# A change to a kernel

A Trainium2 kernel in raw Bass. Each change is traced through the code before it is run; then its result is given, and at the end why.

## The inputs

From the reference program:

~~~python
D_MODEL = 1024
BATCH = 1
SEQ = 256
DEPTH = 2
CTX_LEN = 256
GRID_W = 64
EPS = 1e-6
A_WIDTH = D_MODEL // 4
A_HEADS = 4
A_HEAD_DIM = A_WIDTH // A_HEADS
CHUNK = 128
B_WIDTH = D_MODEL // 2
B_HEADS = 4
B_V_DIM = B_WIDTH // B_HEADS
B_QK_DIM = B_V_DIM // 2
ROPE_AXIS_DIM = B_QK_DIM // 2
ROPE_THETA = 10000.0
Q_BLOCK = 128
C_WIDTH = D_MODEL // 4
C_CONV = 31
MIX_WIDTH = A_WIDTH + B_WIDTH + C_WIDTH
QK_COLS = B_HEADS * 2 * B_QK_DIM
COL_A = 0
COL_Q = COL_A + 2 * A_WIDTH
COL_K = COL_Q + QK_COLS
COL_V = COL_K + QK_COLS
COL_C = COL_V + B_WIDTH
IN_COLS = COL_C + 2 * C_WIDTH
D_FF = ((8 * D_MODEL // 3 + 127) // 128) * 128
FFN_CONV = 3
F32 = jnp.float32
CHUNK_2 = 64
HEAD_DIM = 64
ROT_DIM = HEAD_DIM // 4
ROPE_THETA_2 = 500000.0
N_HEADS_A = 6
N_HEADS_B = 5
N_HEADS_C = 5
WIDTH_A = N_HEADS_A * HEAD_DIM
WIDTH_B = N_HEADS_B * HEAD_DIM
WIDTH_C = N_HEADS_C * HEAD_DIM
MIX_WIDTH_2 = WIDTH_A + WIDTH_B + WIDTH_C
IDX_HEADS = 8
IDX_DIM = 64
TOPK_MAX = 256
def setup_inputs(seed=0):
    out = dict(first_inputs(seed))
    for name, value in second_inputs(seed + 1).items():
        if name != "x":
            out[name + "_2"] = value
    return out
def setup_inputs(seed=0):
    import zlib
    import numpy as np
    out = dict(_drawn_inputs(seed))
    spreads = {}
    factors = {'ln_v_g': 3.315,
     'ln_v_b': 7.24,
     'b_s': 7.297,
     'q_norm_g': 5.54,
     'k_norm_g': 5.204,
     'conv_b': 8.0,
     'ln_c_g': 4.159,
     'ln_c_b': 8.0,
     'ffn_conv_b': 4.86,
     'ada_b_2': 5.612,
     'norm1_g_2': 5.146,
     'rel_bias_2': 4.992,
     'norm2_g_2': 3.903}
    for name, (base, spread) in spreads.items():
        noise = np.random.default_rng([zlib.crc32(name.encode()), seed]).standard_normal(out[name].shape)
        drawn = base * np.exp(spread * noise) if base else spread * noise
        out[name] = __import__('jax').numpy.asarray(drawn.astype(out[name].dtype))
    for name, factor in factors.items():
        out[name] = (out[name] * factor).astype(out[name].dtype)
    return out
~~~

## The kernel

This version passes the check below. Parts that the changes do not touch are left out, as marked.

~~~python
import math
import numpy as np
import concourse.bass as bass
from concourse import mybir
from concourse.alu_op_type import AluOpType as ALU
F32 = mybir.dt.float32
I32 = mybir.dt.int32
ACT = mybir.ActivationFunctionType
AX = mybir.AxisListType.X
P = 128
D = 1024
KT = D // P
T = 256
TT = T // P
EPS = 1e-6
DEPTH = 2
FF = 2816
HT = FF // P
H1, V1 = 4, 128
QK1 = 64
TAPS = 31
HALO = TAPS // 2
NT2 = 6 * D // P
CHUNK = 4096
MODCHUNK = 2048
MODS_PER_LAYER = 6 * D // 256
NHA, NHB, NHC = 6, 5, 5
HD = 64
IDX_H = 8
TOPK = 64
VW = HD * (NHA + NHB + NHC)
FILL, TAKEN, TAKEN_UNDER = -3.0e38, -3.3e38, -3.2e38
MASKED = -1.0e30
ARENA = 12704
def columns(*parts):
    at, out = 0, {}
    for name, n in parts:
        out[name] = at
        at += n
    return out, at
C1, N1 = columns(("norm1", KT), ("norm2", KT), ("qg", 1), ("kg", 1), ("subg", 1), ("conv_b", 2),
                 ("lnc_g", 2), ("lnc_b", 2), ("fw", 3 * HT), ("fb", HT), ("conv_w", 2 * TAPS),
                 ("lnv_g", 256), ("lnv_b", 256), ("lam", 4 * QK1), ("b_s", 2 * P), ("w_sT", 4 * P))
B2_TILES = 21
C2, N2 = columns(("norm1", KT), ("norm2", KT), ("bin", B2_TILES), ("bgate", 3 * KT), ("bf", 1),
                 ("bv", VW), ("bwi", IDX_H), ("rel", NHB * T))
CC, NC = columns(("ident", P), ("ones", P), ("half", P), ("rot1", P), ("rot2", P), ("cos1", T),
# ... lines 48 to 50 left out
    def __init__(self):
        self.per_turn, self.released = {}, {}
class Token:
    def __init__(self, sem, count, loops):
        self.sem, self.count, self.loops = sem, count, loops
class Sem:
    def __init__(self, prog, name):
        self.prog, self.name, self.h, self.count = prog, name, prog.nc.alloc_semaphore(name), 0
        prog.sems.append(self)
    def add(self, n):
        self.count += n
        return Token(self, self.count, tuple(self.prog.loops))
    def now(self):
        return self.add(0)
TILE_CHUNKS = [("ki", "qi0", "qi1", "qi2"), ("qi3", "kb0", "kb1", "kc0"), ("kc1", "kbc4", "qb0", "qb1"),
               ("qc0", "qc1", "qbc4", "ka0"), ("ka1", "ka2", "qa0", "qa1"), ("qa2",)]
class Loop:
    def __init__(self, number, turns):
        self.number, self.turns, self.it, self.open = number, turns, None, True
class Prog:
    def __init__(self, nc, plan, final):
        self.nc, self.plan, self.final = nc, plan, final
        self.loops, self.sems, self.n_loops = [], [], 0
    def value(self, token, turns_back=0):
        v = token.count
        for loop in token.loops:
# ... lines 77 to 101 left out
class Engine:
    CREDIT = 2048
    def __init__(self, prog, name, e):
        self.prog, self.e, self.sem, self.seen = prog, e, Sem(prog, "steps_" + name), {}
        e.sem_inc(self.sem.h, self.CREDIT)
        self.sem.count = self.CREDIT
    def wait(self, *tokens):
        for t in tokens:
            key = (t.sem.name, t.loops)
            if t.loops == tuple(self.prog.loops) and self.seen.get(key, 0) >= t.count:
                continue
            self.e.wait_ge(t.sem.h, self.prog.value(t))
            if t.loops == tuple(self.prog.loops):
                self.seen[key] = t.count
    def did(self, instruction):
        instruction.then_inc(self.sem.h, 1)
        return self.sem.add(1)
    def dma(self, out, in_, sem):
        self.e.dma_start(out, in_).then_inc(sem.h, 16)
        return sem.add(16)
class Slot:
    def __init__(self, prog, name, ap, free=()):
        self.prog, self.name, self.ap, self.free, self.home = prog, name, ap, list(free), ()
        self.turns, self.held = None, False
    def claim(self, engine):
        engine.wait(*self.free)
        if self.prog.loops and self.home != tuple(self.prog.loops):
            for t in self.prog.plan.released.get((self.prog.loops[-1].number, self.name), []):
                sem = next(s for s in self.prog.sems if s.name == t[0])
                token = Token(sem, t[1], tuple(self.prog.loops))
                engine.e.wait_ge(sem.h, self.prog.value(token, turns_back=1))
        return self.ap
    def release(self, *tokens):
        self.free, self.home = list(tokens), tuple(self.prog.loops)
        if self.held:
            self.held = False
            self.turns.idle.append(self)
        if self.prog.loops and not self.prog.final:
            self.prog.plan.released[(self.prog.loops[-1].number, self.name)] = [
                (t.sem.name, t.count) for t in tokens]
class Turns:
    def __init__(self, slots):
        self.slots, self.idle = slots, list(slots)
        for s in slots:
            s.turns = self
    def next(self):
        s = self.idle.pop(0)
        s.held = True
        return s
def interleave(*tasks, beside=()):
    for _ in together(*tasks):
        for b in beside:
            next(b, None)
def together(*tasks):
    tasks = list(tasks)
    while tasks:
        for t in list(tasks):
            if next(t, "done") == "done":
                tasks.remove(t)
        yield
def abreast(width, tasks):
    waiting, running = list(tasks), []
    while waiting or running:
        while waiting and len(running) < width:
            running.append(waiting.pop(0))
        for t in list(running):
            if next(t, "done") == "done":
                running.remove(t)
        yield
def in_turn(*tasks):
    for t in tasks:
        yield from t
def build(nc, a, plan, final):
    g = Prog(nc, plan, final)
    PE, ACTE, V, POOL, SP = (Engine(g, n, e) for n, e in (
        ("pe", nc.tensor), ("act", nc.scalar), ("dve", nc.vector), ("pool", nc.gpsimd), ("sp", nc.sync)))
    A = ACTE
    def sb(name, *shape):
        return nc.alloc_sbuf_tensor("sb_" + name, [P, *shape], F32)
    ring = Turns([Slot(g, f"ring{i}", sb(f"ring{i}", CHUNK)) for i in range(2)])
    ring_full = [Sem(g, f"weights_landed{i}") for i in range(2)]
    modring = Turns([Slot(g, f"modring{i}", sb(f"modring{i}", MODCHUNK)) for i in range(2)])
    mod_full = [Sem(g, f"mod_weights_landed{i}") for i in range(2)]
    param_full = Sem(g, "params_landed")
    setup_full = Sem(g, "setup_landed")
    out_full = Sem(g, "out_landed")
    x = sb("x", KT, 2 * T)
    h = sb("h", KT, 2 * T)
    mix = sb("mix", KT, 2 * T)
    h_slot, mix_slot = Slot(g, "h", h), Slot(g, "mix", mix)
    arena = sb("arena", ARENA)
    arena_slot = Slot(g, "arena", arena)
    const = sb("const", NC)
    params = [sb(f"params{i}", max(N1, N2)) for i in range(2)]
    mods = sb("mods", 4 * NT2, 2)
    acoef = sb("acoef", 2, KT)
    acoef_slot = Slot(g, "acoef", acoef)
    tmps = Turns([Slot(g, f"tmp{i}", sb(f"tmp{i}", 2 * T)) for i in range(8)])
    cols = Turns([Slot(g, f"cols{i}", sb(f"cols{i}", 16)) for i in range(16)])
    probs_t = Turns([Slot(g, f"probsT{i}", sb(f"probsT{i}", 4, T)) for i in range(2)])
    psum = nc.alloc_psum_tensor("psum", [P, 8, 512], F32)
    banks = Turns([Slot(g, f"bank{i}", psum[:, i, :]) for i in range(7)])
    mod_bank = Slot(g, "mod_bank", psum[:, 7, :])
    cos2, sin2 = sb("cos2", T), sb("sin2", T)
    def C(name, n):
        return const[:, CC[name]:CC[name] + n]
    ident, ones, half = C("ident", P), C("ones", P), C("half", P)
    eps = C("eps", 1)
    SP.dma(const[:], a["const"], setup_full)
    SP.dma(x[:, :, 0:T], a["x"], setup_full)
    s_x = SP.dma(x[:, :, T:2 * T], a["ctx"], setup_full)
    for e in (PE, A, V, POOL):
        e.wait(s_x)
    stream = {"main": 0}
    def load_chunk(index=None, src=None, width=CHUNK):
        slot = ring.next()
        n = ring.slots.index(slot)
        slot.claim(SP)
        if src is None:
            src = a["w_main"][bass.ds(index, 1)].rearrange("a p n -> p (a n)")
        return slot, SP.dma(slot.ap[:, 0:width], src, ring_full[n])
    def next_chunk():
        i = stream["main"]
        stream["main"] += 1
        return load_chunk(i)
    def btile(w, rhs, col, width=512, m=P, kts=KT, n=T, ready=None, pause=KT):
        bank = banks.next()
        bank.claim(PE)
        for k in range(kts):
            if ready is not None:
                PE.wait(ready[k])
            i = nc.tensor.matmul(bank.ap[0:m, 0:n], w[:, k * width + col:k * width + col + m],
                                 rhs[:, k, 0:n], start=k == 0, stop=k == kts - 1)
            if k % pause == pause - 1 and k < kts - 1:
                yield
        return bank, PE.did(i)
    def atile(w, lhs, tok0, col, ncols, width=512, pause=KT):
        bank = banks.next()
        bank.claim(PE)
        for k in range(KT):
            i = nc.tensor.matmul(bank.ap[:, 0:ncols], lhs[:, k, tok0:tok0 + P],
                                 w[:, k * width + col:k * width + col + ncols],
                                 start=k == 0, stop=k == KT - 1)
            if k % pause == pause - 1 and k < KT - 1:
                yield
        return bank, PE.did(i)
# ... lines 248 to 250 left out
    turn_cols = sb("turn_cols", 11, KT)
    for turn in range(11):
        v = 0 if turn < 4 else 2
        t_turn = V.did(nc.vector.tensor_copy(turn_cols[:, turn, :], c_cols[:, v * KT:(v + 1) * KT]))
    acc = Turns([Slot(g, f"modacc{i}", sb(f"modacc{i}", 256)) for i in range(4)])
    mods_done = [None]
    def load_mod_chunk(j):
        slot = modring.next()
        slot.claim(POOL)
        return slot, POOL.dma(slot.ap[:], a["w_mod"][bass.ds(j, 1)].rearrange("a p n -> p (a n)"),
                              mod_full[modring.slots.index(slot)])
    def mod_out(j, vectors, t_sum):
        V.wait(t_sum)
        for v in range(vectors):
            t_mod = V.did(nc.vector.tensor_tensor(
                mods[:, bass.ds(j * 2, 2), v], mod_bank.ap[:, 2 * v:2 * v + 2],
                const[:, bass.ds(j * 2 + CC["b_mod"], 2)], ALU.add))
        mod_bank.release(t_mod)
        mods_done[0] = t_mod
    def mod_task(j, vectors):
        slot, landed = load_mod_chunk(j)
        V.wait(landed, t_turn)
        accs = [acc.next() for _ in vectors]
        last = [None] * len(vectors)
        for ac in accs:
            ac.claim(V)
        for k in range(KT):
            for v, cv in enumerate(vectors):
                w = slot.ap[:, k * 256:(k + 1) * 256]
                if k == 0:
                    last[v] = V.did(nc.vector.tensor_scalar(accs[v].ap[:], w, cv[:, k:k + 1], None, ALU.mult))
                else:
                    V.wait(last[v])
                    last[v] = V.did(nc.vector.scalar_tensor_tensor(
                        accs[v].ap[:], w, cv[:, k:k + 1], accs[v].ap[:], ALU.mult, ALU.add))
            if k < KT - 1:
                yield
        slot.release(last[-1])
        yield
        mod_bank.claim(PE)
        for v, ac in enumerate(accs):
            PE.wait(last[v])
            for t in range(2):
                i = nc.tensor.matmul(mod_bank.ap[:, 2 * v + t:2 * v + t + 1], ac.ap[:, t * P:(t + 1) * P],
                                     ones[:, 0:1], start=True, stop=True)
            t_sum = PE.did(i)
            ac.release(t_sum)
        mod_out(j, len(vectors), t_sum)
        yield
    def mod_direct(j):
        slot, landed = load_mod_chunk(j)
        PE.wait(landed, t_c)
        mod_bank.claim(PE)
        both = c_cols[:, 0:2 * KT].rearrange("p (v k) -> p k v", v=2)
        for t in range(2):
            for k in range(KT):
                i = nc.tensor.matmul(mod_bank.ap[:, 0:4].rearrange("p (v t) -> p t v", t=2)[:, t, :],
                                     slot.ap[:, k * 256 + t * P:k * 256 + (t + 1) * P], both[:, k, :],
                                     start=k == 0, stop=k == KT - 1)
            yield
        t_sum = PE.did(i)
        slot.release(t_sum)
        mod_out(j, 2, t_sum)
    lat_c, ctx_c, c2 = (c_cols[:, v * KT:(v + 1) * KT] for v in range(3))
    def mod(layer, which, k, v):
        t = layer * NT2 + which * KT + k
        return mods[:, t, v:v + 1]
    def rstd_of(bank, token, n, scale, tmp=None):
        s = tmp or tmps.next()
        s.claim(A)
        A.wait(token)
        t = A.did(nc.scalar.activation(s.ap[:, 0:n], bank.ap[:, 0:n], ACT.Sqrt, bias=eps, scale=scale))
        bank.release(t)
        V.wait(t)
        return s, V.did(nc.vector.reciprocal(s.ap[:, 0:n], s.ap[:, 0:n]))
    def sum_squares(src, tiles, n, sum_matrix=None, after=()):
        bank = banks.next()
        bank.claim(PE)
        for k in range(tiles):
            sq = tmps.next()
            sq.claim(A)
            A.wait(*after)
            t = A.did(nc.scalar.activation(sq.ap[:, 0:n], src(k), ACT.Square))
            PE.wait(t)
            t = PE.did(nc.tensor.matmul(bank.ap[:, 0:n], sum_matrix if sum_matrix is not None else ones,
                                        sq.ap[:, 0:n], start=k == 0, stop=k == tiles - 1))
            sq.release(t)
        return bank, t
    sqacc = arena[:, ARENA - 2 * T:ARENA]
    def add_squares(k, n, t_x, first=False):
        V.wait(t_x)
        xs = x[:, bass.ds(k, 1), 0:n].rearrange("p a n -> p (a n)")
        if first:
            return V.did(nc.vector.tensor_tensor(sqacc[:, 0:n], xs, xs, ALU.mult))
        sq = tmps.next()
        sq.claim(V)
        t = V.did(nc.vector.tensor_tensor(sq.ap[:, 0:n], xs, xs, ALU.mult))
        V.wait(t)
        t = V.did(nc.vector.tensor_tensor(sqacc[:, 0:n], sqacc[:, 0:n], sq.ap[:, 0:n], ALU.add))
        sq.release(t)
        return t
    def x_rstd(n, t_sq):
        bank = banks.next()
        bank.claim(PE)
        PE.wait(t_sq)
        t = PE.did(nc.tensor.matmul(bank.ap[:, 0:n], ones, sqacc[:, 0:n], start=True, stop=True))
        return rstd_of(bank, t, n, 1.0 / D)
    def norm_modulated(layer, norm_g, scale_v, shift_v, n, rs, t_r):
        V.wait(mods_done[0])
        A.wait(mods_done[0])
        acoef_slot.claim(V)
        for v in range(n // T):
            base = layer * NT2 + scale_v * KT
            t_a = V.did(nc.vector.scalar_tensor_tensor(
                acoef[:, v, :], mods[:, base:base + KT, v], 1.0, norm_g, ALU.add, ALU.mult))
        V.wait(t_a, t_r)
        h_slot.claim(V)
        ready = []
        for k in range(KT):
            for v in range(n // T):
                seg = slice(v * T, (v + 1) * T)
                t = V.did(nc.vector.scalar_tensor_tensor(
                    h[:, k, seg], x[:, k, seg], acoef[:, v, k:k + 1], rs.ap[:, seg], ALU.mult, ALU.mult))
                A.wait(t)
                t_h = A.did(nc.scalar.activation(h[:, k, seg], h[:, k, seg], ACT.Identity,
                                                 bias=mod(layer, shift_v, k, v)))
            ready.append(t_h)
        rs.release(t)
        acoef_slot.release(t)
        return ready
    def residual(bank, token, k, gate, n):
        V.wait(token)
        for v in range(n // T):
            seg = slice(v * T, (v + 1) * T)
            xs = x[:, bass.ds(k, 1), seg].rearrange("p a n -> p (a n)")
            t = V.did(nc.vector.scalar_tensor_tensor(xs, bank.ap[:, seg], gate(v), xs, ALU.mult, ALU.add))
        bank.release(t)
        return t
    def project_residual(layer, which, n, src, ready):
        V.wait(mods_done[0])
        for c in range(2):
            slot, landed = next_chunk()
            PE.wait(landed)
            for i in range(4):
                k = c * 4 + i
                bank, t_pe = yield from btile(slot.ap, src, i * P, n=n, ready=ready)
                t = residual(bank, t_pe, k, lambda v: mod(layer, which, k, v), n)
                t = add_squares(k, n, t, first=k == 0)
                yield
            slot.release(t_pe)
        return t, t_pe
    hid = arena[:, 0:HT * 2 * T].rearrange("p (k n) -> p k n", k=HT)
    def feed_forward(layer, par, n, ready, mods_beside, mods_down):
        arena_slot.claim(V)
        V.wait(mods_done[0])
        first = stream["main"]
        tokens = {}
        def gate_value(turn, i, ready=None):
            slot, landed = load_chunk(turn * 2 + (first + i))
            PE.wait(landed)
            for j in range(2):
                gate, t_gate = yield from btile(slot.ap, h, j * P, n=n, ready=ready, pause=4)
                value, t_value = yield from btile(slot.ap, h, 256 + j * P, n=n, pause=4)
                tile = turn * 4 + (2 * i + j)
                out = hid[:, bass.ds(tile, 1), 0:n].rearrange("p a n -> p (a n)")
                act = tmps.next()
                act.claim(A)
                A.wait(t_gate)
                if par is None:
                    t_act = A.did(nc.scalar.activation(act.ap[:, 0:n], gate.ap[:, 0:n], ACT.Silu))
                    gate.release(t_act)
                else:
                    def tap(d):
                        return par[:, bass.ds(tile * 3 + (C1["fw"] + d), 1)]
                    t_act = A.did(nc.scalar.activation(
                        act.ap[:, 0:n], gate.ap[:, 0:n], ACT.Identity,
                        bias=par[:, bass.ds(tile + C1["fb"], 1)], scale=tap(1)))
                    V.wait(t_act)
                    a3 = act.ap[:, 0:n].rearrange("p (g t) -> p g t", t=T)
                    g3 = gate.ap[:, 0:n].rearrange("p (g t) -> p g t", t=T)
                    t_tap = V.did(nc.vector.scalar_tensor_tensor(
                        a3[:, :, 1:T], g3[:, :, 0:T - 1], tap(0), a3[:, :, 1:T], ALU.mult, ALU.add))
                    V.wait(t_tap)
                    t_tap = V.did(nc.vector.scalar_tensor_tensor(
                        a3[:, :, 0:T - 1], g3[:, :, 1:T], tap(2), a3[:, :, 0:T - 1], ALU.mult, ALU.add))
                    gate.release(t_tap)
                    A.wait(t_tap)
                    t_act = A.did(nc.scalar.activation(act.ap[:, 0:n], act.ap[:, 0:n], ACT.Silu))
                V.wait(t_act, t_value)
                tokens["hid"] = V.did(nc.vector.tensor_tensor(out, act.ap[:, 0:n], value.ap[:, 0:n], ALU.mult))
                act.release(tokens["hid"])
                value.release(tokens["hid"])
                yield
            slot.release(t_value)
            tokens["pe"] = t_value
        interleave(gate_value(0, 0, ready), in_turn(*mods_beside(0, 0)))
        def body(it):
            for i in range(2):
                interleave(gate_value(it, 1 + i), in_turn(*mods_beside(it, 1 + i)))
        g.loop((HT // 2 - 1) // 2, body)
        h_slot.release(tokens["pe"])
        stream["main"] += HT // 2
        PE.wait(tokens["hid"])
        down = stream.setdefault("down", 0)
        def down_tile(it, i, first_of_all=False):
            slot, landed = load_chunk(width=HT * P, src=a["w_down"][bass.ds(it * 2 + (down + i), 1)]
                                      .rearrange("a p n -> p (a n)"))
            PE.wait(landed)
            bank, t = yield from btile(slot.ap, hid, 0, width=P, kts=HT, n=n, pause=3)
            slot.release(t)
            tokens["pe"] = t
            t = residual(bank, t, it * 2 + i,
                         lambda v: mods[:, bass.ds(it * 2 + (layer * NT2 + 5 * KT + i), 1), v], n)
            tokens["sq"] = add_squares(it * 2 + i, n, t, first=first_of_all)
            yield
        for i in range(2):
            interleave(down_tile(0, i, i == 0), in_turn(*mods_down(i)))
        def down_body(it):
            for i in range(2):
                interleave(down_tile(it, 2 + i), in_turn(*mods_down(it * 2 + (2 + i))))
        g.loop(KT // 2 - 1, down_body)
        stream["down"] += KT
        arena_slot.release(tokens["pe"], tokens["sq"])
        return tokens["sq"]
    par_slots = [Slot(g, "params0", params[0]), Slot(g, "params1", params[1])]
    def load_params(layer):
        slot = par_slots[layer % 2]
        slot.claim(POOL)
        if layer < 2:
            return POOL.dma(slot.ap[:, 0:N1], a["p1"][layer], param_full)
        return POOL.dma(slot.ap[:, 0:N2], a["p2"][layer - 2], param_full)
    def rope(src, t_src, rot, cos, sin, out):
        bank = banks.next()
        bank.claim(PE)
        PE.wait(t_src)
        t_rot = PE.did(nc.tensor.matmul(bank.ap[:, 0:T], rot, src, start=True, stop=True))
        yield
        tc, ts = tmps.next(), tmps.next()
        tc.claim(POOL)
        POOL.wait(t_src)
        t_c = POOL.did(nc.gpsimd.tensor_tensor(tc.ap[:, 0:T], src, cos, ALU.mult))
        ts.claim(V)
        V.wait(t_rot)
        t_s = V.did(nc.vector.tensor_tensor(ts.ap[:, 0:T], bank.ap[:, 0:T], sin, ALU.mult))
        bank.release(t_s)
        yield
        V.wait(t_c, t_s)
        t = V.did(nc.vector.tensor_tensor(out, tc.ap[:, 0:T], ts.ap[:, 0:T], ALU.add))
        tc.release(t)
        ts.release(t)
        return t
    def tiles_then(jobs, last=None):
        before = last
        for product, finisher in jobs:
            got = {}
            def run(product=product):
                got["r"] = yield from product
            yield from together(run(), *([before] if before else []))
            before = finisher(*got["r"]) if finisher else None
        if before:
            yield from before
    def carve(at, *shape):
        n = 1
        for s in shape:
            n *= s
        ap = arena[:, at:at + n]
        if len(shape) == 2:
            ap = ap.rearrange("p (a b) -> p a b", a=shape[0])
        if len(shape) == 3:
            ap = ap.rearrange("p (a b c) -> p a b c", a=shape[0], b=shape[1])
        return ap, at + n
    qT, at = carve(0, H1, 2 * T)
    kT, at = carve(at, H1, 2 * T)
    vtok, at = carve(at, 2 * TT, H1 * V1)
    u, at = carve(at, 2, 2 * T)
    vg, at = carve(at, 2 * TT, 256)
    cpad, at = carve(at, 2, 2, T + 2 * HALO)
    assert at <= ARENA
    def first_layer(layer, par_full, rs, t_r, spare):
        last = layer == DEPTH - 1
        nq = T if last else 2 * T
        groups = nq // T
        lam_init = 0.8 - 0.6 * math.exp(-0.3 * layer)
        par = params[layer % 2]
        def pc(name, n, off=0):
            return par[:, C1[name] + off:C1[name] + off + n]
        for e in (PE, A, V, POOL):
            e.wait(par_full)
        ready = norm_modulated(layer, pc("norm1", KT), 1, 0, 2 * T, rs, t_r)
        dots = cols.next()
        dots.claim(V)
# ... lines 542 to 553 left out
        V.wait(t)
        lam_neg = sb(f"lam_neg{layer}", 2)
        t = V.did(nc.vector.tensor_scalar(lam_neg[:, 0:1], dots.ap[:, 4:5], -lam_init, None, ALU.add))
        t_lam = V.did(nc.vector.tensor_scalar(lam_neg[:, 1:2], pc("subg", 1), 1.0 - lam_init, None, ALU.mult))
        dots.release(t)
        for e in (A, V, POOL):
            arena_slot.claim(e)
            mix_slot.claim(e)
        done = {}
        def conv_inputs():
# ... lines 564 to 567 left out
            for i in range(2):
                gb, t_gb = yield from btile(slot.ap, h, (2 + i) * P, n=nq, ready=ready)
                ab, t_ab = yield from btile(slot.ap, h, i * P, n=nq)
                sg = tmps.next()
                sg.claim(A)
# ... lines 573 to 583 left out
        def convolution():
# ... lines 585 to 613 left out
            yield
            bank, t = sum_squares(lambda k: ys[k].ap[:, 0:nq], 2, nq, after=[t])
            yield
            rs, t_rs = rstd_of(bank, t, nq, 1.0 / 256)
# ... lines 618 to 627 left out
        def qk_finish(bank, t_pe, name, hd, out, gain, n):
# ... lines 629 to 632 left out
            sq.claim(A)
            t_sq = A.did(nc.scalar.activation(sq.ap[:, 0:n], bank.ap[:, 0:n], ACT.Square))
            bank.release(t_sq)
            yield
            ss = banks.next()
            ss.claim(PE)
            PE.wait(t_sq)
            t_ss = PE.did(nc.tensor.matmul(ss.ap[:, 0:n], half, sq.ap[:, 0:n], start=True, stop=True))
            yield
# ... lines 642 to 650 left out
            yield
            done[name, hd] = yield from rope(raw.ap[:, 0:T], t_n, C("rot1", P), C("cos1", T), C("sin1", T),
                                             out[:, hd, 0:T])
            raw.release(done[name, hd])
        def in_chunk(jobs):
            slot, landed = next_chunk()
            PE.wait(landed)
            jobs = jobs(slot.ap)
            for n, (product, finisher) in enumerate(jobs):
                def run(product=product, n=n):
                    bank, t = yield from product
                    if n == len(jobs) - 1:
                        slot.release(t)
                    return bank, t
                yield run(), finisher
        def finish_value(tt):
            def f(bank, t_pe):
                A.wait(t_pe)
                done["v"] = A.did(nc.scalar.activation(vtok[:, tt, :], bank.ap[:, :], ACT.Copy))
                bank.release(done["v"])
                yield
            return f
        def gmlp():
            slot, landed = next_chunk()
            PE.wait(landed)
            for i in range(2):
                bank, t_pe = yield from btile(slot.ap, h, i * P, n=nq, pause=2)
                A.wait(t_pe)
                t_u = A.did(nc.scalar.activation(u[:, i, 0:nq], bank.ap[:, 0:nq], ACT.Gelu_apprx_tanh))
                bank.release(t_u)
                yield
            for tt in range(nq // P):
                bank, t_pe = yield from atile(slot.ap, h, tt * P, 256, 256, pause=2)
                A.wait(t_pe)
                t_vg = A.did(nc.scalar.activation(vg[:, tt, :], bank.ap[:, 0:256], ACT.Gelu_apprx_tanh))
# ... lines 686 to 800 left out
                ins = nc.tensor.matmul(o.ap[:, 0:T], vtok[:, k0 // P + kt, hd * V1:(hd + 1) * V1],
                                       pt.ap[:, kt, :], start=kt == 0, stop=kt == nkt - 1)
            t = PE.did(ins)
            pt.release(t)
            yield
            V.wait(t)
            q0 = qtiles[0] * P
            done["o", hd] = V.did(nc.vector.tensor_copy(mix[:, 2 + hd, q0:q0 + T], o.ap[:, 0:T]))
            o.release(done["o", hd])
            yield
        def sub_norm(hd):
            m = mix[:, 2 + hd, 0:nq]
            bank, t = sum_squares(lambda k: m, 1, nq, after=[done["o", hd]])
            yield
            rs, t = rstd_of(bank, t, nq, 1.0 / V1)
            yield
            V.wait(t)
            done["yb", hd] = V.did(nc.vector.scalar_tensor_tensor(m, m, lam_neg[:, 1:2], rs.ap[:, 0:nq],
                                                                  ALU.mult, ALU.mult))
            rs.release(done["yb", hd])
            yield
        interleave(conv_inputs(), beside=[spare])
        def projections():
            for name, out, gain, n in (("k", kT, pc("kg", 1), 2 * T), ("q", qT, pc("qg", 1), nq)):
                yield from in_chunk(lambda w: [
                    (btile(w, h, hd * P, n=n, pause=2, ready=ready),
                     lambda bank, t, hd=hd: qk_finish(bank, t, name, hd, out, gain, n)) for hd in range(H1)])
            yield from in_chunk(lambda w: [(atile(w, h, tt * P, 0, H1 * V1, pause=2), finish_value(tt))
                                           for tt in range(2 * TT)])
        interleave(tiles_then(projections()), convolution(), beside=[spare])
        units = []
        for hd in range(H1):
            units.append(diff_head(hd, (0, 1), 0, 2 * T))
            if not last:
                units.append(diff_head(hd, (2, 3), T, T))
        interleave(abreast(2, units), gmlp(), beside=[spare])
        interleave(abreast(2, [sub_norm(hd) for hd in range(H1)]), beside=[spare])
        outs = [done["ya"], done["ya"], *(done["yb", hd] for hd in range(H1)), done["yc"], done["yc"]]
        got = {}
        def out_task():
            got["r"] = yield from project_residual(layer, 2, nq, mix, outs)
        interleave(out_task(), spare)
        t_sq, t_pe = got["r"]
        mix_slot.release(t_pe)
        arena_slot.release(t_pe, done["yc"], t_sq)
        rs, t_r = x_rstd(nq, t_sq)
        return nq, par, norm_modulated(layer, pc("norm2", KT), 4, 3, nq, rs, t_r)
    def finished(task):
        while True:
            try:
                next(task)
            except StopIteration as e:
                return e.value
    def none(*_):
        return ()
    par_tok = [load_params(0), load_params(1)]
    interleave(in_turn(*[mod_direct(j) for j in range(0, 8, 2)]),
               in_turn(*[mod_task(j, [lat_c, ctx_c]) for j in range(1, 8, 2)]))
    bank, t = sum_squares(lambda k: x[:, k, :], KT, 2 * T)
    rs, t_r = rstd_of(bank, t, 2 * T, 1.0 / D)
    spare = in_turn(*[mod_task(j, [lat_c, ctx_c]) for j in range(8, 24)])
    nq, par, ready = first_layer(0, par_tok[0], rs, t_r, spare)
    def beside_first(turn, i):
        n = turn * 2 + i
        cv = turn_cols[:, bass.ds(n, 1), :].rearrange("p a k -> p (a k)")
        return [mod_task(n * 4 + (32 + m), [cv]) for m in range(4)]
    t_sq = feed_forward(0, par, nq, ready, beside_first, lambda i: [mod_task(i + 24, [lat_c, ctx_c])])
    par_slots[0].release(t_sq)
    par_tok.append(load_params(2))
    rs, t_r = x_rstd(nq, t_sq)
    nq, par, ready = first_layer(1, par_tok[1], rs, t_r, iter(()))
    t_sq = feed_forward(1, par, nq, ready, lambda turn, i: [] if i == 0 else
                        [mod_task(turn * 4 + (2 * i + 74 + m), [c2]) for m in range(2)], none)
    par_slots[1].release(t_sq)
    par_tok.append(load_params(3))
    pos_i = nc.alloc_sbuf_tensor("sb_pos", [P, T], I32)
    t = SP.dma(pos_i[:], a["pos"], setup_full)
    ang, turns_f = tmps.next(), tmps.next()
    turns_i = nc.alloc_sbuf_tensor("sb_turns", [P, T], I32)
    ang.claim(V)
    turns_f.claim(V)
    V.wait(t)
    t = V.did(nc.vector.tensor_copy(ang.ap[:, 0:T], pos_i[:]))
    V.wait(t)
    t_ang = V.did(nc.vector.tensor_scalar(ang.ap[:, 0:T], ang.ap[:, 0:T], C("inv", 1), None, ALU.mult))
    parts, rest = [], 2 * math.pi
    for bits in (8, 11, 11):
        e = 2.0 ** (math.floor(math.log2(rest)) - bits + 1)
        parts.append(math.floor(rest / e) * e)
        rest -= parts[-1]
    parts.append(rest)
    for table, shift in ((sin2, 0.0), (cos2, 0.25)):
        V.wait(t_ang)
        t = V.did(nc.vector.tensor_scalar(turns_f.ap[:, 0:T], ang.ap[:, 0:T], 1 / (2 * math.pi), shift, ALU.mult, ALU.add))
        V.wait(t)
        t = V.did(nc.vector.tensor_copy(turns_i[:], turns_f.ap[:, 0:T]))
        V.wait(t)
        t = V.did(nc.vector.tensor_copy(turns_f.ap[:, 0:T], turns_i[:]))
        V.wait(t)
        t = V.did(nc.vector.tensor_copy(table[:], ang.ap[:, 0:T]))
        for part in parts:
            V.wait(t)
            t = V.did(nc.vector.scalar_tensor_tensor(table[:], turns_f.ap[:, 0:T], -part, table[:], ALU.mult, ALU.add))
        V.wait(t)
        t = V.did(nc.vector.tensor_scalar(table[:], table[:], shift * 2 * math.pi, math.pi, ALU.add, ALU.min))
        V.wait(t)
        t = V.did(nc.vector.tensor_scalar(table[:], table[:], -math.pi, None, ALU.max))
        A.wait(t)
        t_tab = A.did(nc.scalar.activation(table[:], table[:], ACT.Sin))
    ang.release(t)
    turns_f.release(t)
    for e in (V, POOL):
        e.wait(t_tab)
    qT2, kT2 = mix[:, :, T:2 * T], h[:, :, T:2 * T]
    qiT, at = carve(0, 4, T)
    kiT, at = carve(at, T)
    v2, at = carve(at, TT, VW)
    gates, at = carve(at, 3 * KT, T)
    idx, at = carve(at, TT, T)
    work, at = carve(at, TT, T)
    wi, at = carve(at, TT, IDX_H)
    cmask, at = carve(at, NHC, 3 * P)
    fcum, at = carve(at, T)
    fcol, at = carve(at, TT, NHC)
    assert at <= ARENA, at
    def second_layer(layer, par_full, t_sq):
        par = params[layer % 2]
        def pc(name, n, off=0):
            return par[:, C2[name] + off:C2[name] + off + n]
        rel = pc("rel", NHB * T).rearrange("p (h n) -> p h n", h=NHB)
        for e in (PE, A, V, POOL):
            e.wait(par_full)
        t_rel = V.did(nc.vector.memset(rel[0:64, :, T - 64:T], MASKED))
        rs, t_r = x_rstd(T, t_sq)
        for e in (A, V, POOL):
            arena_slot.claim(e)
            mix_slot.claim(e)
            h_slot.claim(e)
        ready = norm_modulated(layer, pc("norm1", KT), 1, 0, T, rs, t_r)
        done = {}
        n5, nb = slice(0, NHC), NHB * HD
        def chunk_jobs(make):
            slot, landed = next_chunk()
            PE.wait(landed)
            jobs = make(slot.ap)
            for n, (product, finisher) in enumerate(jobs):
                def run(product=product, n=n):
                    bank, t = yield from product
                    if n == len(jobs) - 1:
                        slot.release(t)
                    return bank, t
                yield run(), finisher
        def placed(bias, out, name):
            def f(bank, t_pe):
                A.wait(t_pe)
                done[name] = A.did(nc.scalar.activation(out, bank.ap[:, 0:T], ACT.Identity, bias=pc("bin", 1, bias)))
                bank.release(done[name])
                yield
            return f
        def rotated(bias, out, name):
            def f(bank, t_pe):
                raw = tmps.next()
                raw.claim(A)
                A.wait(t_pe)
                t = A.did(nc.scalar.activation(raw.ap[:, 0:T], bank.ap[:, 0:T], ACT.Identity, bias=pc("bin", 1, bias)))
                bank.release(t)
                yield
                done[name] = yield from rope(raw.ap[:, 0:T], t, C("rot2", P), cos2[:], sin2[:], out)
                raw.release(done[name])
            return f
        def valued(tt, v0, n, name):
            def f(bank, t_pe):
                V.wait(t_pe)
                done[name] = V.did(nc.vector.tensor_tensor(v2[:, tt, v0:v0 + n], bank.ap[:, 0:n], pc("bv", n, v0), ALU.add))
                bank.release(done[name])
                yield
            return f
        def index_weights(tt):
            def f(bank, t_pe):
                V.wait(t_pe)
                t = V.did(nc.vector.tensor_tensor(wi[:, tt, :], bank.ap[:, 0:IDX_H], pc("bwi", IDX_H), ALU.add))
                bank.release(t)
                V.wait(t)
                done["wi"] = V.did(nc.vector.tensor_scalar(wi[:, tt, :], wi[:, tt, :], IDX_H ** -0.5 * HD ** -0.5,
                                                           None, ALU.mult))
                yield
            return f
        def forget_gates(bank, t_pe):
# ... lines 989 to 1019 left out
            for hd in range(NHC):
# ... lines 1021 to 1028 left out
                bank.release(t)
                POOL.wait(t)
                for c0, n, base in ((0, P, 0), (P, T, P)):
                    done["cmask"] = POOL.did(nc.gpsimd.affine_select(
                        out=cmask[:, hd, c0:c0 + n], in_=cmask[:, hd, c0:c0 + n], compare_op=ALU.is_ge,
                        fill=MASKED, base=base, pattern=[[-1, n]], channel_multiplier=1))
# ... lines 1035 to 1139 left out
        def scaled_plus(table):
            def f(out, s, qt, nk):
                return V.did(nc.vector.scalar_tensor_tensor(out, s, HD ** -0.5, table(qt, nk), ALU.mult, ALU.add))
            return f
        def forget(hd):
            def f(out, s, qt, nk):
                lg = tmps.next()
                lg.claim(V)
                t = V.did(nc.vector.tensor_scalar(lg.ap[:, 0:nk], s, HD ** -0.5, fcol[:, qt, hd:hd + 1], ALU.mult, ALU.add))
                V.wait(t)
                c0 = qt * P
                t = V.did(nc.vector.tensor_tensor(out, lg.ap[:, 0:nk], cmask[:, hd, c0:c0 + nk], ALU.add))
                lg.release(t)
                return t
            return f
# ... lines 1155 to 1158 left out
        def tile_jobs(chunk):
            return lambda w: [(btile(w, h, i * P, pause=2, ready=ready),
                               (rotated if n[1] in "ai" else placed)(order.index(n), places[n], n))
                              for i, n in enumerate(chunk)]
        def value_jobs(col, v0, n, name):
            return lambda w: [(atile(w, h, tt * P, col, n, pause=2), valued(tt, v0, n, name)) for tt in range(TT)]
        def first_chunks():
            yield from chunk_jobs(lambda w: [
                (btile(w, h, nb + IDX_H, m=NHC, pause=2, ready=ready), forget_gates),
                *value_jobs(0, NHA * HD, nb, "vb")(w),
                *[(atile(w, h, tt * P, nb, IDX_H, pause=2), index_weights(tt)) for tt in range(TT)]])
            for chunk in TILE_CHUNKS[:2]:
                yield from chunk_jobs(tile_jobs(chunk))
        def other_chunks():
            yield from chunk_jobs(tile_jobs(TILE_CHUNKS[2]))
            yield from chunk_jobs(value_jobs(0, NHA * HD + nb, NHC * HD, "vc"))
            for chunk in TILE_CHUNKS[3:5]:
                yield from chunk_jobs(tile_jobs(chunk))
            yield from chunk_jobs(lambda w: tile_jobs(TILE_CHUNKS[5])(w) + value_jobs(P, 0, NHA * HD, "va")(w))
        def gated(j):
            def f(bank, t_pe):
                A.wait(t_pe)
                done["gates"] = A.did(nc.scalar.activation(gates[:, j, :], bank.ap[:, 0:T], ACT.Sigmoid,
                                                           bias=pc("bgate", 1, j)))
                bank.release(done["gates"])
                yield
            return f
        def gate_chunks():
            for c in range(6):
                yield from chunk_jobs(lambda w: [(btile(w, h, i * P, pause=3), gated(c * 4 + i)) for i in range(4)])
        interleave(tiles_then(first_chunks()))
        indexer = in_turn(index(0), index(1))
# ... lines 1191 to 1193 left out
        for hd in range(NHB):
            tile, p0, q = (3 + hd // 2, 64 * (hd % 2), f"b{hd // 2}") if hd < 4 else (7, 0, "bc4")
            bc_heads.append(head(tile, p0, NHA * HD + hd * HD, scaled_plus(lambda qt, nk, hd=hd: rel[:, hd, T - nk:T]),
                                 ("q" + q, "k" + q, "rel", "vb")))
        for hd in range(NHC):
            tile, p0, q = (5 + hd // 2, 64 * (hd % 2), f"c{hd // 2}") if hd < 4 else (7, 64, "bc4")
            bc_heads.append(head(tile, p0, (NHA + NHB) * HD + hd * HD, forget(hd), ("q" + q, "k" + q, "cmask", "vc")))
        for hd in range(NHA):
            a_heads.append(head(hd // 2, 64 * (hd % 2), hd * HD, scaled_plus(lambda qt, nk: work[:, qt, 0:nk]),
                                (f"qa{hd // 2}", f"ka{hd // 2}", "sel", "va")))
        interleave(tiles_then(gate_chunks()), abreast(2, bc_heads), in_turn(indexer, abreast(2, a_heads)))
# ... lines 1205 to 1209 left out
        for c in range(2):
            slot, landed = next_chunk()
            PE.wait(landed)
            for i in range(4):
                j = c * 4 + i
                parts = []
                for br, kts in enumerate((((0, 0, P), (1, 0, P), (2, 0, P)), ((3, 0, P), (4, 0, P), (7, 0, 64)),
                                          ((5, 0, P), (6, 0, P), (7, 64, P)))):
                    bank = banks.next()
                    bank.claim(PE)
                    for n, (k, r0, r1) in enumerate(kts):
                        ins = nc.tensor.matmul(bank.ap[:, 0:T], slot.ap[r0:r1, k * 512 + i * P:k * 512 + (i + 1) * P],
                                               mix[r0:r1, k, 0:T], start=n == 0, stop=n == 2)
# ... lines 1223 to 1240 left out
        def out_task():
            got["r"] = yield from project_residual(layer, 2, T, h, y_ready)
        interleave(out_task())
        t_sq, t_pe = got["r"]
        h_slot.release(t_pe)
        arena_slot.release(t_pe, t_sq)
        rs, t_r = x_rstd(T, t_sq)
        ready = norm_modulated(layer, pc("norm2", KT), 4, 3, T, rs, t_r)
        t_sq = feed_forward(layer, None, T, ready, none, none)
        par_slots[layer % 2].release(t_sq)
        return t_sq
    tmps = Turns([Slot(g, f"half{2 * i + j}", s.ap[:, j * T:(j + 1) * T], s.free)
                  for i, s in enumerate(tmps.slots) for j in range(2)])
    probs_t = Turns([Slot(g, f"half_probsT{2 * i + j}", s.ap[:, 2 * j:2 * j + 2, :], s.free)
                     for i, s in enumerate(probs_t.slots) for j in range(2)])
    t_sq = second_layer(2, par_tok[2], t_sq)
    t_sq = second_layer(3, par_tok[3], t_sq)
    rs, t_rs = x_rstd(T, t_sq)
    V.wait(t_rs)
    h_slot.claim(V)
    for k in range(KT):
        t = V.did(nc.vector.scalar_tensor_tensor(h[:, k, 0:T], x[:, k, 0:T], const[:, CC["final"] + k:CC["final"] + k + 1],
                                                 rs.ap[:, 0:T], ALU.mult, ALU.mult))
        SP.wait(t)
        t_out = SP.dma(a["out"][:, k, :], h[:, k, 0:T], out_full)
    SP.wait(t_out)
    return g.plan
def k_major(w):
    k, n = w.shape
    return w.reshape(k // P, P, n).transpose(1, 0, 2).reshape(P, -1)
def by_column(v):
    return v.reshape(-1, P).T
def on_all(v):
    return np.broadcast_to(v.reshape(1, -1), (P, v.size))
def lay_out(i):
    i = {n: np.asarray(v) for n, v in i.items()}
    f32 = np.float32
    def padded(w, n=CHUNK):
        out = np.zeros((P, n), f32)
        out[:, :w.shape[1]] = w
        return out
# ... lines 1282 to 1291 left out
    qb, kb, vb, qc, kc, vc, fc, ga = 1736, 2056, 2376, 2696, 3016, 3336, 3656, 3661
    r = lambda c, n: list(range(c, c + n))
    cols = {"ki": r(ki, 64) + r(ki, 64), "qbc4": r(qb + 256, 64) + r(qc + 256, 64),
            "kbc4": r(kb + 256, 64) + r(kc + 256, 64)}
# ... lines 1296 to 1303 left out
    def take(w, cols):
        out = np.zeros((D, 512), f32)
        out[:, :len(cols)] = w[:, cols]
        return k_major(out)
# ... lines 1308 to 1317 left out
    mod = [k_major(w[l][:, c:c + 256]) for w in (i["w_mod"], i["ada_w_2"]) for l in range(DEPTH)
           for c in range(0, 6 * D, 256)]
    p1 = np.zeros((DEPTH, P, N1), f32)
    p2 = np.zeros((DEPTH, P, N2), f32)
    def put(dst, where, name, v):
        dst[:, where[name]:where[name] + v.shape[1]] = v
    for l in range(DEPTH):
        q = p1[l]
        put(q, C1, "norm1", by_column(i["norm1_g"][l]))
        put(q, C1, "norm2", by_column(i["norm2_g"][l]))
# ... lines 1328 to 1332 left out
        put(q, C1, "lnc_b", by_column(i["ln_c_b"][l]))
        put(q, C1, "fw", i["ffn_conv_w"][l].reshape(3, HT, P).transpose(2, 1, 0).reshape(P, -1))
        put(q, C1, "fb", by_column(i["ffn_conv_b"][l]))
        put(q, C1, "conv_w", i["conv_w"][l].reshape(TAPS, 2, P).transpose(2, 1, 0).reshape(P, -1))
# ... lines 1337 to 1341 left out
        put(q, C1, "w_sT", i["w_s"][l].transpose(2, 0, 1).reshape(P, -1))
        q = p2[l]
        b = i["b_in_2"][l]
        put(q, C2, "norm1", by_column(i["norm1_g_2"][l]))
# ... lines 1346 to 1382 left out
    for hd in range(NHC):
        const[hd, CC["onehot"] + hd * P:CC["onehot"] + (hd + 1) * P] = 1
    tokens = lambda t: np.ascontiguousarray(t[0].T.reshape(KT, P, T).transpose(1, 0, 2))
    return {
        "w_main": np.stack(main), "w_down": np.stack(down), "w_mod": np.stack(mod), "p1": p1, "p2": p2,
        "const": const, "x": tokens(i["x"]), "ctx": tokens(i["ctx"]),
        "pos": np.ascontiguousarray(np.broadcast_to(i["positions_2"].astype(np.int32), (P, T))),
    }
def kernel(**inputs):
    import concourse.bacc as bacc
    from concourse.bass_utils import run_bass_kernel_spmd
    arrays = lay_out(inputs)
    plan = Plan()
    for final in (False, True):
        nc = bacc.Bacc("TRN2", target_bir_lowering=False, num_devices=1)
        aps = {n: nc.dram_tensor(n, list(v.shape), mybir.dt.from_np(v.dtype), kind="ExternalInput").ap()
               for n, v in arrays.items()}
        aps["out"] = nc.dram_tensor("out", [P, KT, T], F32, kind="ExternalOutput").ap()
# ... lines 1401 to 1405 left out
~~~

## The check

Each version is built for the chip and then run in the instruction-level simulator with its race detector on. The run must end, and the outputs must be finite and agree with the reference within bounds. A version can fail by a data race, a semaphore race, a deadlock, NaN or inf, wrong values, a read of memory that it has not written, or a refusal by the build. The simulator fills memory that was never written with NaN and refuses most reads of bytes that still belong to an earlier tile. The race detector takes semaphore waits and drains, with what follows from them, as order. Queue order serves between TensorE's matmuls and transposes, except in the row-tile case below; on another engine it does not order a compute instruction's write after an earlier compute instruction's read, whatever the distance. It also counts as data races, when nothing orders them, two engines on one PSUM bank and 32-partition quadrant, reads included; two matmuls from different row tiles of one tiling mode into one bank and quadrant; and two Pool instructions in which different Q7 cores both read or both write the same 16 partitions, the cores being counted from each operand's start partition. A wait on an engine's compute instruction covers its earlier compute instructions. Most reads of SBUF or PSUM bytes last written under another tensor's name are refused, padding included.

## Change 1, to the kernel above

~~~diff
--- before.py
+++ after.py
@@ -400,7 +400,7 @@
             slot.release(t_pe)
         return t, t_pe
     hid = arena[:, 0:HT * 2 * T].rearrange("p (k n) -> p k n", k=HT)
-    def feed_forward(layer, par, n, ready, mods_beside, mods_down):
+    def feed_forward(layer, par, n, ready, mods_beside, mods_down, pause=4):
         arena_slot.claim(V)
         V.wait(mods_done[0])
         first = stream["main"]
@@ -409,8 +409,8 @@
             slot, landed = load_chunk(turn * 2 + (first + i))
             PE.wait(landed)
             for j in range(2):
-                gate, t_gate = yield from btile(slot.ap, h, j * P, n=n, ready=ready, pause=4)
-                value, t_value = yield from btile(slot.ap, h, 256 + j * P, n=n, pause=4)
+                gate, t_gate = yield from btile(slot.ap, h, j * P, n=n, ready=ready, pause=pause)
+                value, t_value = yield from btile(slot.ap, h, 256 + j * P, n=n, pause=pause)
                 tile = turn * 4 + (2 * i + j)
                 out = hid[:, bass.ds(tile, 1), 0:n].rearrange("p a n -> p (a n)")
                 act = tmps.next()
@@ -456,7 +456,7 @@
             slot, landed = load_chunk(width=HT * P, src=a["w_down"][bass.ds(it * 2 + (down + i), 1)]
                                       .rearrange("a p n -> p (a n)"))
             PE.wait(landed)
-            bank, t = yield from btile(slot.ap, hid, 0, width=P, kts=HT, n=n, pause=3)
+            bank, t = yield from btile(slot.ap, hid, 0, width=P, kts=HT, n=n, pause=2)
             slot.release(t)
             tokens["pe"] = t
             t = residual(bank, t, it * 2 + i,
@@ -853,9 +853,9 @@
                 return e.value
     def none(*_):
         return ()
-    par_tok = [load_params(0), load_params(1)]
     interleave(in_turn(*[mod_direct(j) for j in range(0, 8, 2)]),
                in_turn(*[mod_task(j, [lat_c, ctx_c]) for j in range(1, 8, 2)]))
+    par_tok = [load_params(0), load_params(1)]
     bank, t = sum_squares(lambda k: x[:, k, :], KT, 2 * T)
     rs, t_r = rstd_of(bank, t, 2 * T, 1.0 / D)
     spare = in_turn(*[mod_task(j, [lat_c, ctx_c]) for j in range(8, 24)])
@@ -864,13 +864,13 @@
         n = turn * 2 + i
         cv = turn_cols[:, bass.ds(n, 1), :].rearrange("p a k -> p (a k)")
         return [mod_task(n * 4 + (32 + m), [cv]) for m in range(4)]
-    t_sq = feed_forward(0, par, nq, ready, beside_first, lambda i: [mod_task(i + 24, [lat_c, ctx_c])])
+    t_sq = feed_forward(0, par, nq, ready, beside_first, lambda i: [mod_task(i + 24, [lat_c, ctx_c])], pause=1)
     par_slots[0].release(t_sq)
     par_tok.append(load_params(2))
     rs, t_r = x_rstd(nq, t_sq)
     nq, par, ready = first_layer(1, par_tok[1], rs, t_r, iter(()))
     t_sq = feed_forward(1, par, nq, ready, lambda turn, i: [] if i == 0 else
-                        [mod_task(turn * 4 + (2 * i + 74 + m), [c2]) for m in range(2)], none)
+                        [mod_task(turn * 4 + (2 * i + 74 + m), [c2]) for m in range(2)], none, pause=2)
     par_slots[1].release(t_sq)
     par_tok.append(load_params(3))
     pos_i = nc.alloc_sbuf_tensor("sb_pos", [P, T], I32)
~~~

### Trace

1. The diff, hunk by hunk:
 - `feed_forward` gains the parameter `pause=4`.
 - `gate_value` passes `pause` to its two `btile` calls, touching ring slots, `h` and banks 0 to 6.
 - `down_tile` goes from `pause=3` to `pause=2`, touching `hid` and one bank.
 - `par_tok = [load_params(0), load_params(1)]` moves below the first modulation block, touching the POOL queue, `params0`, `params1` and `params_landed`.
 - Layer 0 passes `pause=1` and layer 1 passes `pause=2`. Layers 2 and 3 keep 4.

2. Yield counts. In `btile` the test is `k % pause == pause - 1 and k < kts - 1`. With kts=8, pause 1 yields after k=0..6 (7), pause 2 after 1, 3, 5 (3), and pause 4 after 3 (1). With kts=22, pause 2 yields after 1, 3, ..., 19 (10), where pause 3 gave 7. At pause 1, `k % 1 == 0` holds for every k. No matmul is dropped: start stays at k=0, stop at the last k, and `PE.did(i)` takes the generator's own last `i`.

3. Can a mod matmul now fall inside an open accumulation group and clear its bits? `mod_task` writes `mod_bank`, which is `psum[:, 7, :]`, while `btile` takes banks 0 to 6. The Trainium skill's PSUM page confines the clear to the output's own 2 KiB bank and written quadrants. The groups stay whole.

4. Slots held across the extra yields. In `gate_value`, `gate` is held while `value` is built, so 2 of 7 banks. `act` is claimed after the value product and released before the next yield. The mod tasks run `in_turn`, one at a time, with one or two of 4 `acc` slots and one of 2 `modring` slots. One ring slot is out at a time. `idle.pop(0)` never meets an empty list.

5. Does layer 0 still finish its mod work? `together` runs every task to its end, so the split of yields changes placement only. At turn 0, i=0, n=0 gives j=32..35. At the last turn, 5, i=2, n=12 would exceed 11 turns if it existed. Correction: `beside_first` receives `1 + i` with `it` from 0 to (11-1)//2 - 1 = 4, so n tops out at 4*2+2=10 and j at 75. Layer 1 gives 76 upwards. Down gives j=24..31. All indices are unchanged.

6. Loop reuse. A claim in a loop waits on `plan.released` from the preceding turn, and both builds trace the same new interleaving. A slot released repeatedly keeps its last release. First turns wait on a step value reduced by one turn, no higher than the count at the loop's start. The body of `loop` is left out; its call is unchanged. Every token waited on was emitted earlier, so reordering by yields forms no cycle.

7. Operands under the new order. `ready[k]` is waited for before each k of the first chunk's gate products, and the value products and later chunks follow on PE. In the down phase `residual` reads layer 0 mods tiles 40..47, written by j=20..23, which `interleave(out_task(), spare)` finished. `V.wait(mods_done[0])` precedes. Concurrent writes go to j=24..31, tiles 48..63, disjoint. `sqacc` starts at 12192 while `hid` ends at 22*512=11264, so they do not meet.

8. The moved loads. Does anything in the modulation block read `params`? `mod_direct` and `mod_task` read ring data, `c_cols` or `turn_cols`, `ones` and `const`; none is `params`. The first reads come in `first_layer`, after `e.wait(par_full)` on PE, A, V and POOL. The slots have no earlier tenant.

9. Semaphore `params_landed`. The loads give counts 16 and 32, and layer 0 waits for 16. Formerly both loads stood ahead of the mod DMAs on POOL, whose landings were waited for first. Now POOL issues load 0, load 1 and then waits for 16 with both in flight. Can load 1's increments meet it? The skill's DMA page says two DMAs sharing one semaphore can fill a count early on silicon. The old code also waited for 16 with no param semaphore wait between the loads, so its order rested on POOL queue order too, by way of later landings. If queue order counts per DMA, load 0's 16 arrive first and the wait stays unique. If only per-engine pieces are ordered, the wait can be met by a mixture. This remains possible, not certain.

10. The later waits: 32 with load 2 in flight is preceded by mod landings from `spare` issued behind load 1, and 48 with load 3 in flight is preceded by layer 1's mod landings. Both keep their former footing.

11. Weighing: the pause changes only shuffle independent banks and slots. The riskiest new access is the read of `params0` behind a wait for 16 while load 1 is in flight; the line that closes it is `e.wait(par_full)`, given queue order of POOL's DMAs. A pass is the likelier forecast, with a semaphore race as the main alternative.

Verdict before the run: it passes the check (chance of passing: 73 in 100).

### Result

The version failed with a semaphore race.

~~~text
SemaphoreRace: Pool (I-470) waits for semaphore $109 params_landed >= 16, which can be met by Pool (I-335) (incremented it to 16) and also by Pool (I-336) (incremented it to 32): on hardware the wait may pass after either.
~~~

## Trying a fix

Step 9 already found this: Pool's wait I-470 for `params_landed` >= 16 has loads I-335 (to 16) and I-336 (to 32) both unwaited ahead of it. A repair can separate their counts. One semaphore per `params` slot does so and keeps the moved line.

~~~diff
--- before.py
+++ after.py
@@ -183,5 +183,5 @@
     modring = Turns([Slot(g, f"modring{i}", sb(f"modring{i}", MODCHUNK)) for i in range(2)])
     mod_full = [Sem(g, f"mod_weights_landed{i}") for i in range(2)]
-    param_full = Sem(g, "params_landed")
+    param_full = [Sem(g, f"params_landed{i}") for i in range(2)]
     setup_full = Sem(g, "setup_landed")
     out_full = Sem(g, "out_landed")
@@ -478,6 +478,6 @@
         slot.claim(POOL)
         if layer < 2:
-            return POOL.dma(slot.ap[:, 0:N1], a["p1"][layer], param_full)
-        return POOL.dma(slot.ap[:, 0:N2], a["p2"][layer - 2], param_full)
+            return POOL.dma(slot.ap[:, 0:N1], a["p1"][layer], param_full[layer % 2])
+        return POOL.dma(slot.ap[:, 0:N2], a["p2"][layer - 2], param_full[layer % 2])
     def rope(src, t_src, rot, cos, sin, out):
         bank = banks.next()
~~~

Layers 0 and 2 raise one semaphore to 16 and 32, layers 1 and 3 the other. Load 2 or 3 claims its slot behind `t_sq`, which follows every wait for the earlier load on that semaphore, so no wait has a rival increment. The cost is one more semaphore, and a left-out use of `param_full` is unlikely. A fault in the new pauses could still lie hidden, but they touch separate banks and slots. Chance of passing: 91 in 100.

The patched version passed the check.

The run confirms that the separate counts remove the race and that the new pauses and moved loads pass together; no run tested any of those hunks alone, and the patched version was not run on a chip. The patch cures the fault. It gives up no overlap and no part of the change, at the cost of one more semaphore. A Pool wait for load 0 before load 1 is issued would also serve, but loses their overlap.

## Why change 1 failed

When Pool waited for 16, load 1's increments were in flight, ordered neither after that wait nor after load 0's increments, which the wait counts. Before the move, Pool issued eight mod chunks through the two slots of `modring` behind both loads. `slot.claim(POOL)` waited for consumers that had waited for a full landing. The DMA page says each engine's increment lands after its earlier writes, so both loads were down. A chip is exposed too: a count filled early leaves stale bytes, here in `params0`.

The trace in hindsight. Step 9 reached the right place and then discounted it. It cited the page's warning and still graded the fault "possible, not certain". It left open that "queue order counts per DMA", although by the same page a DMA's 16 engines finish independently and nothing orders DMAs across them. The check fails a wait that different increments can meet, so a possible mixture is enough.

Step 9 also said the old order "rested on POOL queue order too". That treated alike a wait behind later observed landings and a wait behind none. The `slot.claim(POOL)` calls in `load_mod_chunk`, now ahead of the loads, would have shown what was lost.

Step 11 named `e.wait(par_full)` as the closing line, but that is the racing wait itself. The yield counts of step 2, the indices of step 5 as corrected there, and the footing of the later waits in step 10 hold.

To carry over. When DMA loads that share a semaphore are moved later, check what the engine still waits on between their issue and the first wait for a partial count. If both are in flight there, and the later load's increments are ordered neither after the wait nor after the earlier load's increments, the wait races. Issue order on one queue does not give that order when the loads are spread over several DMA engines.
